# A change to a kernel

A Trainium2 kernel in Tile. Each change is traced through the code before it is run; then its result is given, and at the end why.

## The reference

~~~python
import math
import jax, jax.numpy as jnp
from jax import lax
import numpy as np
D_MODEL = 1024
BATCH = 1
SEQ = 512
DEPTH = 1
HEAD_DIM = 64
SWA_HEADS = 8
SWA_KV_HEADS = 2
SWA_GROUP = SWA_HEADS // SWA_KV_HEADS
WINDOW = 128
DIFF_HEADS = 4
DIFF_VDIM = 2 * HEAD_DIM
BLOCK = 128
D_FF = 2816
CONV_WIDTH = 3
RMS_EPS = 1e-6
NEG_INF = -1e30
SWA_Q = SWA_HEADS * HEAD_DIM
SWA_KV = SWA_KV_HEADS * HEAD_DIM
DIFF_QK = DIFF_HEADS * 2 * HEAD_DIM
DIFF_V = DIFF_HEADS * DIFF_VDIM
IN_COLS = SWA_Q + 2 * SWA_KV + 2 * DIFF_QK + DIFF_V + 2 * D_MODEL
kernel_name = "hybrid_swa_sink_diffattn_alibi_convffn_adaln"
def _rmsnorm(x, g):
    xf = x.astype(jnp.float32)
    y = xf * lax.rsqrt(jnp.mean(xf * xf, axis=-1, keepdims=True) + RMS_EPS)
    return (y * g.astype(jnp.float32)).astype(x.dtype)
def _alibi_slopes(n):
    return jnp.array([2.0 ** (-8.0 * (i + 1) / n) for i in range(n)], dtype=jnp.float32)
def _sliding_window_attention(q, k, v, sinks, slopes):
    b, s, _, d = q.shape
    nb = s // BLOCK
    qb = q.reshape(b, nb, BLOCK, SWA_KV_HEADS, SWA_GROUP, d)
    def with_prev(t):
        tb = t.reshape(b, nb, BLOCK, SWA_KV_HEADS, d)
        prev = jnp.concatenate([jnp.zeros_like(tb[:, :1]), tb[:, :-1]], axis=1)
        return jnp.concatenate([prev, tb], axis=2)
    kb, vb = with_prev(k), with_prev(v)
    scores = jnp.einsum('bnqkgd,bnskd->bnkgqs', qb, kb).astype(jnp.float32) * (d ** -0.5)
    qi = jnp.arange(BLOCK)[:, None]
    kj = jnp.arange(2 * BLOCK)[None, :]
    delta = qi + BLOCK - kj
    key_pos = jnp.arange(nb)[:, None, None] * BLOCK - BLOCK + kj[None]
    valid = (delta >= 0) & (delta < WINDOW) & (key_pos >= 0)
    bias = -slopes[:, :, None, None] * delta.astype(jnp.float32)
    scores = jnp.where(valid[None, :, None, None], scores + bias, NEG_INF)
    sink = jnp.broadcast_to(sinks.astype(jnp.float32).reshape(SWA_KV_HEADS, SWA_GROUP, 1, 1),
                            scores.shape[:-1] + (1,))
    probs = jax.nn.softmax(jnp.concatenate([scores, sink], axis=-1), axis=-1)[..., :-1]
    out = jnp.einsum('bnkgqs,bnskd->bnqkgd', probs.astype(v.dtype), vb)
    return out.reshape(b, s, SWA_HEADS * d)
def _diff_attention(q, k, v, lam, lam_init, subln_g, slopes):
    b, s = q.shape[:2]
    nb = s // BLOCK
    qb = jnp.moveaxis(q.reshape(b, nb, BLOCK, DIFF_HEADS, 2, HEAD_DIM), 1, 0)
    key_pos = jnp.arange(s)
    scale = HEAD_DIM ** -0.5
    def block_fn(args):
        qblk, n = args
        scores = jnp.einsum('bqhmd,bshmd->bhmqs', qblk, k).astype(jnp.float32) * scale
        q_pos = n * BLOCK + jnp.arange(BLOCK)
        delta = q_pos[:, None] - key_pos[None, :]
        scores = scores - slopes[:, None, None, None] * delta.astype(jnp.float32)
        scores = jnp.where(delta >= 0, scores, NEG_INF)
        p = jax.nn.softmax(scores, axis=-1)
        a = p[:, :, 0] - lam * p[:, :, 1]
        return jnp.einsum('bhqs,bshe->bqhe', a.astype(v.dtype), v)
    out = lax.map(block_fn, (qb, jnp.arange(nb)))
    out = jnp.moveaxis(out, 0, 1).reshape(b, s, DIFF_HEADS, DIFF_VDIM)
    out = _rmsnorm(out, subln_g) * (1.0 - lam_init)
    return out.reshape(b, s, DIFF_V)
def _conv_ffn(h, w_up, conv_w, conv_b, w_down):
    u = h @ w_up
    a, g = jnp.split(u, 2, axis=-1)
    s = a.shape[1]
    ap = jnp.pad(a, ((0, 0), (CONV_WIDTH - 1, 0), (0, 0)))
    a = ap[:, 0:s] * conv_w[0] + ap[:, 1:s + 1] * conv_w[1] + ap[:, 2:s + 2] * conv_w[2] + conv_b
    return (jax.nn.gelu(a, approximate=False) * g) @ w_down
def setup_inputs(seed: int = 0) -> dict:
    key = jax.random.key(seed)
    ks = jax.random.split(key, 20)
    nrm = lambda k, shape, s: jax.random.normal(k, shape, jnp.float32) * s
    D = D_MODEL
    return {
        "x": nrm(ks[0], (BATCH, SEQ, D), 1.0),
        "c": nrm(ks[1], (BATCH, D), 1.0),
        "w_ada": nrm(ks[2], (DEPTH, D, 6 * D), 0.5 * D ** -0.5),
        "b_ada": nrm(ks[3], (DEPTH, 6 * D), 0.02),
        "norm1_g": 1.0 + nrm(ks[4], (DEPTH, D), 0.02),
        "w_in": nrm(ks[5], (DEPTH, D, IN_COLS), D ** -0.5),
        "swa_sinks": nrm(ks[6], (DEPTH, SWA_HEADS), 1.0),
        "diff_lambda": nrm(ks[7], (DEPTH, 4, HEAD_DIM), 0.1),
        "diff_subln_g": 1.0 + nrm(ks[8], (DEPTH, DIFF_VDIM), 0.02),
        "w_branch_swa": nrm(ks[9], (DEPTH, SWA_Q, D), SWA_Q ** -0.5),
        "w_branch_diff": nrm(ks[10], (DEPTH, DIFF_V, D), DIFF_V ** -0.5),
        "w_out": nrm(ks[11], (DEPTH, D, D), D ** -0.5),
        "norm2_g": 1.0 + nrm(ks[12], (DEPTH, D), 0.02),
        "w_up": nrm(ks[13], (DEPTH, D, 2 * D_FF), D ** -0.5),
        "conv_w": nrm(ks[14], (DEPTH, CONV_WIDTH, D_FF), CONV_WIDTH ** -0.5),
        "conv_b": nrm(ks[15], (DEPTH, D_FF), 0.02),
        "w_down": nrm(ks[16], (DEPTH, D_FF, D), D_FF ** -0.5),
        "final_g": 1.0 + nrm(ks[17], (D,), 0.02),
    }
def reference(x, c, w_ada, b_ada, norm1_g, w_in, swa_sinks, diff_lambda, diff_subln_g,
              w_branch_swa, w_branch_diff, w_out, norm2_g, w_up, conv_w, conv_b, w_down, final_g):
    b, s, _ = x.shape
    sizes = [SWA_Q, SWA_KV, SWA_KV, DIFF_QK, DIFF_QK, DIFF_V, D_MODEL, D_MODEL]
    points = [int(p) for p in np.cumsum(sizes)[:-1]]
    slopes_swa = _alibi_slopes(SWA_HEADS).reshape(SWA_KV_HEADS, SWA_GROUP)
    slopes_diff = _alibi_slopes(DIFF_HEADS)
    cs = jax.nn.silu(c)
    for l in range(DEPTH):
        mod = cs @ w_ada[l] + b_ada[l]
        shift1, scale1, gate1, shift2, scale2, gate2 = [m[:, None, :] for m in jnp.split(mod, 6, axis=-1)]
        h = _rmsnorm(x, norm1_g[l]) * (1.0 + scale1) + shift1
        proj = h @ w_in[l]
        qa, ka, va, qd, kd, vd, ga, gd = jnp.split(proj, points, axis=-1)
        out_a = _sliding_window_attention(
            qa.reshape(b, s, SWA_HEADS, HEAD_DIM),
            ka.reshape(b, s, SWA_KV_HEADS, HEAD_DIM),
            va.reshape(b, s, SWA_KV_HEADS, HEAD_DIM),
            swa_sinks[l], slopes_swa)
        lam_init = 0.8 - 0.6 * math.exp(-0.3 * l)
        lp = diff_lambda[l].astype(jnp.float32)
        lam = jnp.exp(jnp.sum(lp[0] * lp[1])) - jnp.exp(jnp.sum(lp[2] * lp[3])) + lam_init
        out_d = _diff_attention(
            qd.reshape(b, s, DIFF_HEADS, 2, HEAD_DIM),
            kd.reshape(b, s, DIFF_HEADS, 2, HEAD_DIM),
            vd.reshape(b, s, DIFF_HEADS, DIFF_VDIM),
            lam, lam_init, diff_subln_g[l], slopes_diff)
        merged = (jax.nn.sigmoid(ga) * (out_a @ w_branch_swa[l])
                  + jax.nn.sigmoid(gd) * (out_d @ w_branch_diff[l]))
        x = x + gate1 * (merged @ w_out[l])
        h2 = _rmsnorm(x, norm2_g[l]) * (1.0 + scale2) + shift2
        x = x + gate2 * _conv_ffn(h2, w_up[l], conv_w[l], conv_b[l], w_down[l])
    return _rmsnorm(x, final_g)
_drawn_inputs = setup_inputs
def setup_inputs(seed=0):
    import zlib
    import numpy as np
    out = dict(_drawn_inputs(seed))
    spreads = {}
    factors = {'norm1_g': 8.0,
     'swa_sinks': 100.505,
     'diff_lambda': 3.973,
     'diff_subln_g': 27.309,
     'norm2_g': 8.0,
     'conv_b': 22.233,
     'final_g': 24.826}
    for name, (base, spread) in spreads.items():
        noise = np.random.default_rng([zlib.crc32(name.encode()), seed]).standard_normal(out[name].shape)
        drawn = base * np.exp(spread * noise) if base else spread * noise
        out[name] = __import__('jax').numpy.asarray(drawn.astype(out[name].dtype))
    for name, factor in factors.items():
        out[name] = (out[name] * factor).astype(out[name].dtype)
    return out
~~~

## The kernel

This version passes the check below. Parts that the changes do not touch are left out, as marked.

~~~python
from contextlib import ExitStack
import concourse.bass as bass
import concourse.tile as tile
from concourse import mybir
from concourse.masks import make_identity
from concourse._compat import with_exitstack
F32 = mybir.dt.float32
F32R = mybir.dt.float32r
AF = mybir.ActivationFunctionType
ALU = mybir.AluOpType
PSUM = bass.MemoryType.PSUM
P = 128
D = 1024
S = 512
KT = D // P
NT = S // P
DFF = 2816
FT = DFF // P
EPS = 1e-6
NEG = -1e30
LAM_INIT = 0.2
SWA_PAIRS = 4
DIFF_HEADS = 4
WB = 3
HP = 100000
ST = 6
ADA_LAG = 1
ADA_EVERY = 8
# ... lines 29 to 34 stand in the diff
SWA_FILL = (2, 2, 5, 2, 2, 2, 2, 3)
DIFF_FILL = (3, 2, 4, 2)
WARM_FIRST = 3
WARM_EARLY = 5
WARM = 8
COL_KA = 512
COL_VA = 640
COL_QD = 768
COL_KD = 1280
COL_VD = 1792
COL_GA = 2304
COL_GD = 3328
@with_exitstack
def kernel_body(
    ctx: ExitStack,
    tc: tile.TileContext,
    x: bass.AP,
    c: bass.AP,
    w_ada: bass.AP,
    b_ada: bass.AP,
    norm1_g: bass.AP,
    w_in: bass.AP,
    swa_sinks: bass.AP,
    diff_lambda: bass.AP,
    diff_subln_g: bass.AP,
    w_branch_swa: bass.AP,
    w_branch_diff: bass.AP,
    w_out: bass.AP,
    norm2_g: bass.AP,
    w_up: bass.AP,
    conv_w: bass.AP,
    conv_b: bass.AP,
    w_down: bass.AP,
    final_g: bass.AP,
    out: bass.AP,
):
    nc = tc.nc
    xd, wada, win, wout, wup, wdown = x[0], w_ada[0], w_in[0], w_out[0], w_up[0], w_down[0]
    wba, wbd, od = w_branch_swa[0], w_branch_diff[0], out[0]
    def pool(name, bufs=1, space=None, stack=ctx):
        kw = {} if space is None else {"space": space}
        return stack.enter_context(tc.tile_pool(name=name, bufs=bufs, reuse_waits="tile", **kw))
    cpool = pool("const")
    big = pool("big")
    wp = pool("w")
    ps = pool("ps", space=PSUM)
    def bank(tag, bufs, shape, name, dt=F32):
        return ps.tile(shape, dt, tag=tag, bufs=bufs, name=name)
    def fbank(name):
        return bank("f", 2, [P, S], name)
    def sbank(name, shape=(P, S)):
        return bank("s", 3, list(shape), name)
    def tbank(name, shape=(P, S)):
        return bank("t", 2, list(shape), name)
    def vbank(name):
        return bank("v", 1, [P, S], name)
    def raw_tile(shape, name):
        return wp.tile(shape, F32, tag="raw", bufs=4, name=name)
    splits = []
    def split_pair(raw, shape, name):
        hi = wp.tile(shape, F32R, tag="whi", bufs=WB, name=name + "_h")
        lo = wp.tile(shape, F32R, tag="wlo", bufs=WB, name=name + "_l")
        splits.append(split(hi, lo, raw))
        return hi, lo
    def split(hi, lo, src):
        cast = nc.scalar.copy(hi, src)
        return cast, nc.vector.tensor_sub(lo, src, hi.bitcast(F32))
    def mm3(o, lh, ll, rh, rl, start, stop):
        nc.tensor.matmul(o, lh, rh, start=start, stop=False)
        nc.tensor.matmul(o, lh, rl, start=False, stop=False)
        nc.tensor.matmul(o, ll, rh, start=False, stop=stop)
    def mm3_rows(groups):
        for a, b, start, stop in ((0, 0, True, False), (0, 1, False, False), (1, 0, False, True)):
            for o, lhs, rhs in groups:
                nc.tensor.matmul(o, lhs[a], rhs[b], start=start, stop=stop)
    ones = cpool.tile([P, P], F32, name="ones")
    nc.gpsimd.memset(ones, 1.0)
    ident = cpool.tile([P, P], F32, name="ident")
    make_identity(nc, ident)
    warm = cpool.tile([P, 1], F32, name="warm")
# ... lines 115 to 140 left out
    acc6 = {i: (fbank, sbank, vbank)[(0, 0, 1, 2, 1, 1)[i]](f"a{i}") for i in DONE}
    ones4 = ones.unsqueeze(1).to_broadcast([P, 4, P])
    def keep_warm(n):
        while n:
# ... lines 145 to 208 left out
    pc8 = tbank("pc8", (P, 8))
# ... lines 210 to 216 left out
    pc = tbank("pc", (P, NR))
# ... lines 218 to 225 left out
    ac, mods, wts = {}, {}, {}
    def ac_first(gi, b):
        a = pp.tile([P, 2, P], F32, tag=f"ac{b}", bufs=2, name=f"ac{gi}_{b}")
# ... lines 229 to 233 left out
        ac.setdefault(gi, {})[b] = a
    def ac_ops(gi, low):
# ... lines 236 to 239 left out
        for n, kk in enumerate(order):
            if gi == 1 and n == 2:
                low()
            a = ac[gi][kk % 2]
            nc.vector.scalar_tensor_tensor(a, aw[:, :, kk], cs[:, kk : kk + 1], a, ALU.mult, ALU.add)
        nc.vector.tensor_add(ac[gi][0], ac[gi][0], ac[gi][1])
# ... lines 246 to 256 left out
    def early_mod(gi):
        pa = tbank(f"pa{gi}", (P, 2, P))
        direct(pa, 0, gi, (6, 7))
        return pa
    def reduce_mod(gi, early=None):
        pa = early or tbank(f"pa{gi}", (P, 2, P))
        for j in range(2):
            if early:
                if j:
                    direct(pa, 1, gi, (6, 7))
                nc.tensor.matmul(pa[:, j], ac[gi][0][:, j], ones, start=False, stop=True)
            else:
                nc.tensor.matmul(pa[:, j, 0:1], ac[gi][0][:, j], ones[:, 0:1], start=True, stop=True)
        return pa
    def finish_mod(k, pa):
        m = pp.tile([P, 16], F32, tag="mod", bufs=3, name=f"mod{k}")
        last = nc.vector.scalar_tensor_tensor(
# ... lines 274 to 280 left out
        return last
# ... lines 282 to 307 left out
    def h_turn(k):
        pts[k] = tbank(f"xt{k}")
# ... lines 310 to 312 left out
        hf = pp.tile([P, S], F32, tag="hf", bufs=2, name=f"hf{k}")
# ... lines 314 to 320 left out
    def mm_k(k, part):
        wh, wl = wts[k]
        last = k == KT - 1
        if part == (2 if last else 1):
            return
        for i in DONE:
            for p in (1, 2) if last and part else (0, 1) if part == 0 and not last else (part,):
                lhs, rhs = ((wh, hTh), (wl, hTh), (wh, hTl))[p]
                nc.tensor.matmul(
                    acc6[i], lhs[:, i * P : (i + 1) * P], rhs[k], start=k == 0 and p == 0, stop=last and p == 2
# ... lines 331 to 343 left out
    pts[0] = tbank("xt0")
# ... lines 345 to 348 left out
    pa0 = tbank("pa0", (P, 2, P))
# ... lines 350 to 401 left out
            if gi and gi + 2 < KT:
                ac_first(gi + 2, 1)
                ac_first(gi + 2, 0)
            if gi:
                h_turn(gi + 1)
            last_mod = finish_mod(gi + 1, pa)
            if gi:
                split_lo(gi + 1, 0)
                split_lo(gi + 1, 1)
            h_tile(gi + 1)
        mm_k(gi, 2)
    man.close()
    p1.close()
    at = ExitStack()
    ap = pool("att", stack=at)
    qa = big.tile([P, 4, 2, S], F32R, tag="qa", name="qa")
    ka = big.tile([P, 2, S], F32R, tag="kvA", name="ka")
    va = big.tile([P, 4, P], F32, tag="kvB", name="va")
    outa = [big.tile([P, 4, S], F32R, tag=f"out{g}", name=f"outa{g}") for g in "hl"]
    def evac(hi, lo, src, scale=None):
        if scale is None:
            nc.scalar.copy(hi, src)
            nc.vector.tensor_sub(lo, src, hi.bitcast(F32))
        else:
            nc.scalar.activation(hi, src, AF.Copy, scale=scale)
            return nc.vector.scalar_tensor_tensor(lo, src, scale, hi.bitcast(F32), ALU.mult, ALU.subtract)
    def evac_q(i):
        return evac(qa[:, i, 0], qa[:, i, 1], acc6[i], qsc[:, i : i + 1])
    evac_q(0)
    evac(ka[:, 0], ka[:, 1], acc6[4])
    evac_q(2)
    vT = ap.tile([P, S], F32, tag="tmp", bufs=2, name="vaT")
    nc.scalar.copy(vT, acc6[5])
    read_q1 = evac_q(1)
    def turn_va():
        pv = tbank("pva")
        for t in range(NT):
            nc.tensor.transpose(pv[:, t * P : (t + 1) * P], vT[:, t * P : (t + 1) * P], ident)
        nc.scalar.copy(va, pv.rearrange("p (t d) -> p t d", t=NT))
    pcv = tbank("pcv", (P, 88))
    nc.tensor.transpose(pcv, crow, ident[:88, :88])
    cv = cpool.tile([P, P], F32, name="cv")
    nc.vector.tensor_copy(cv[:, :88], pcv)
    def load_cols(src, col, name):
        r = raw_tile([P, KT, P], name)
        nc.sync.dma_start(r, src[:, col : col + P].rearrange("(a p) n -> p a n", p=P))
        return split_pair(r, [P, KT, P], name)
    def proj(o, wts, rh, rl, sl=slice(0, S)):
        wh, wl = wts
        for k in range(KT):
            mm3(o[:, sl], wh[:, k], wl[:, k], rh[:, k, sl], rl[:, k, sl], k == 0, k == KT - 1)
    man = ExitStack()
    man.enter_context(tc.manual_schedule(engines={nc.tensor.engine}))
    units, loaded, later = [], [], []
    current, tick = [], [0]
    def prefetch():
        while units and len(loaded) < 2:
            load, run = units.pop(0)
            loaded.append((load(), run))
    def fill(n):
        for _ in range(n):
            if not current:
                prefetch()
                if loaded:
                    wts, run = loaded.pop(0)
                    current.append(run(wts))
                    if tick[0]:
                        prefetch()
            if tick[0] == 7:
                prefetch()
            if current:
                try:
                    next(current[0])
                except StopIteration:
                    current.clear()
            for e in list(later):
                e[0] -= 1
                if e[0] <= 0:
                    later.remove(e)
                    e[1]()
# ... lines 482 to 489 stand in the diff
            mm3(o, wh[:, k, cl], wl[:, k, cl], rhs[0][k0 + k], rhs[1][k0 + k], k == 0, k == nk - 1)
            if k < nk - 1:
                yield
    hT = (hTh, hTl)
    class Pair:
        pass
    def swa_scores(i, blocks):
        if 0 in blocks:
            c = pairs[i] = Pair()
            c.mx, c.nm, c.lsum, c.es = (
                ap.tile([P, 2, NT], F32, tag=t, bufs=2, name=f"{t}{i}") for t in ("mx", "nm", "lsum", "es")
            )
            c.sb = [ap.tile([P, 2, P], F32, tag="st0", bufs=2, name=f"st{i}_0")]
            c.sb += [ap.tile([P, 2, 256], F32, tag="st", bufs=ST, name=f"st{i}_{n}") for n in range(1, NT)]
            c.pT = []
        c = pairs[i]
        sps = {
            (g, j): vbank(f"sw{i}_{g}_{j}").rearrange("p (a q) -> p a q", a=2)
            if len(blocks) == NT and (g, j) == (1, 1) else sbank(f"sw{i}_{g}_{j}", (P, 2, 256))
            for g in sorted({n // 2 for n in blocks}) for j in range(2)
        }
        for n in blocks:
            w = P if n == 0 else 2 * P
            k0 = max(0, n - 1) * P
            qs, ks = slice(n * P, (n + 1) * P), slice(k0, k0 + w)
            mm3_rows([
                (
                    sps[n // 2, j][:, n % 2, :w],
                    [qa[64 * j : 64 * j + 64, i, b, qs] for b in range(2)],
                    [ka[64 * j : 64 * j + 64, b, ks] for b in range(2)],
                )
                for j in range(2)
# ... lines 522 to 527 stand in the diff
                        c.sb[n][:, j, :w], sps[n // 2, j][:, n % 2, :w], dsw[:, 256 - w : 256], 1.0, -3e38, ALU.add, ALU.max,
                        c.mx[:, j, n : n + 1],
                    )
    def swa_softmax(i):
        with tc.high_priority(offset=HP):
            c = pairs[i]
            for j in range(2):
                h = i + 4 * j
                slope = 2.0 ** -(h + 1)
                nc.vector.tensor_scalar(c.nm[:, j], c.mx[:, j], -slope, nsink[:, h : h + 1], ALU.mult, ALU.min)
                nc.scalar.activation(c.es[:, j], c.nm[:, j], AF.Exp, bias=sink[:, h : h + 1])
                for n in range(NT):
                    w = P if n == 0 else 2 * P
                    nc.scalar.activation(
                        c.sb[n][:, j, :w], c.sb[n][:, j, :w], AF.Exp, bias=c.nm[:, j, n : n + 1], scale=slope,
                        accum_out=c.lsum[:, j, n : n + 1],
                    )
                nc.vector.tensor_add(c.lsum[:, j], c.lsum[:, j], c.es[:, j])
                nc.vector.reciprocal(c.lsum[:, j], c.lsum[:, j])
                for n in range(NT):
                    w = P if n == 0 else 2 * P
                    sb = c.sb[n][:, j, :w]
                    c.divided = nc.vector.tensor_scalar_mul(sb, sb, c.lsum[:, j, n : n + 1])
    def swa_transpose(i, j):
        c = pairs[i]
        pt = ap.tile([P, 1024], F32, tag="aTh" if j == 0 else "aTl", bufs=2, name=f"pT{i}_{j}")
        for b in range(2):
            wb = 512 if b == 0 else 384
            tp = tbank(f"tp{i}_{j}_{b}")
            for m in range(wb // P):
                kb, n = 2 * b + m // 2, 2 * b + m // 2 + m % 2
                off = (kb - max(0, n - 1)) * P
                nc.tensor.transpose(tp[:, m * P : (m + 1) * P], c.sb[n][:, j, off : off + P], ident)
            with tc.high_priority(offset=HP):
# ... lines 562 to 568 stand in the diff
                rows = slice(64 * j, 64 * j + 64)
                nc.tensor.matmul(
                    o[rows, kb * P : kb * P + w], va[:, kb, rows],
                    pairs[i].pT[j][:, kb * 256 : kb * 256 + w],
                    start=kb == 0, stop=kb == 3, tile_position=(0, 64 * j),
                )
        with tc.high_priority(offset=HP), tc.issue_after(pairs[3].divided.ins) if i == 2 else ExitStack():
            evac(outa[0][:, i], outa[1][:, i], o)
    heads = {}
    def add_head(h):
        def q(wts):
            t = heads[h] = ap.tile([P, 6, S], F32R, tag="qkv", bufs=2, name=f"qkv{h}")
            o = fbank(f"pq{h}")
            yield from steps(o, wts, hT, KT)
            evac(t[:, 0], t[:, 1], o, 2.0 ** (2 * h - 1))
        def k(wts):
            t = heads[h]
            o = fbank(f"pk{h}")
            yield from steps(o, wts, hT, KT)
            evac(t[:, 2], t[:, 3], o)
        def v(wts):
            t = heads[h]
            o = fbank(f"pw{h}")
            yield from steps(o, wts, hT, KT)
            vT = ap.tile([P, S], F32, tag="tmp", bufs=2, name=f"vT{h}")
            with tc.high_priority(offset=HP):
                nc.scalar.copy(vT, o)
            def turn():
                pv = tbank(f"pv{h}")
                for m in range(NT):
                    nc.tensor.transpose(pv[:, m * P : (m + 1) * P], vT[:, m * P : (m + 1) * P], ident)
                evac(t[:, 4], t[:, 5], pv)
            after(V_LAG, turn)
        for run, col in ((q, COL_QD), (k, COL_KD), (v, COL_VD)):
            units.append((lambda col=col: load_cols(win, col + h * P, f"w{col}_{h}"), run))
    AW = 384
    def diff_scores(*ss):
        ops = []
        for s in ss:
            h, n = divmod(s, NT)
            t = heads[h]
            w = (n + 1) * P
            if n == 0:
                firsts[h] = [sbank(f"sd{h}_{m}", (P, 2, 256)) for m in range(2)]
            sps = [
                firsts[h][m][:, n, :w] if n < 2 else (vbank if n + m == 4 else sbank)(f"sd{h}_{n}_{m}")[:, :w]
                for m in range(2)
            ]
            mm3_rows([
                (
                    sps[m],
                    [t[64 * m : 64 * m + 64, b, n * P : (n + 1) * P] for b in range(2)],
                    [t[64 * m : 64 * m + 64, 2 + b, :w] for b in range(2)],
                )
                for m in range(2)
            ])
            ops.append((s, sps, w))
        for s, sps, w in ops:
            h, n = divmod(s, NT)
            mx = ap.tile([P, 2], F32, tag="dmx", bufs=3, name=f"dmx{h}_{n}")
            pm = []
            for m in range(2):
                st = ap.tile([P, w], F32, tag="st", bufs=ST, name=f"sd{h}_{n}_{m}")
                with tc.high_priority(offset=HP):
                    nc.vector.tensor_tensor_reduce(
                        st, sps[m], ddf[:, 512 - w : 512], 1.0, -3e38, ALU.add, ALU.max, mx[:, m : m + 1]
                    )
                pm.append(st)
            scored[s] = mx, pm
    def diff_softmax(*ss):
        with tc.high_priority(offset=HP):
            for s in ss:
                nc.vector.tensor_scalar_mul(scored[s][0], scored[s][0], -(2.0 ** (-2 * (s // NT + 1))))
            behind = ExitStack()
            for s in ss:
                h, n = divmod(s, NT)
                slope = 2.0 ** (-2 * (h + 1))
                mx, pm = scored[s]
                lsum = ap.tile([P, 2], F32, tag="dls", bufs=3, name=f"dls{h}_{n}")
                for m in range(2):
                    exp = nc.scalar.activation(
                        pm[m], pm[m], AF.Exp, bias=mx[:, m : m + 1], scale=slope, accum_out=lsum[:, m : m + 1]
                    )
                nc.vector.reciprocal(lsum, lsum)
                nc.vector.tensor_mul(lsum[:, 1:2], lsum[:, 1:2], nlam)
                nc.vector.tensor_scalar_mul(pm[1], pm[1], lsum[:, 1:2])
                last = nc.vector.scalar_tensor_tensor(pm[0], pm[0], lsum[:, 0:1], pm[1], ALU.mult, ALU.add)
                probs[s] = pm[0]
                behind.enter_context(tc.issue_after(exp.ins))
                behind.enter_context(tc.issue_after(last.ins))
            behind.close()
    def diff_transpose(s):
        h, n = divmod(s, NT)
        if n == 0:
            aTs[h] = [ap.tile([P, 1664], F32R, tag=g, bufs=2, name=f"{g}{h}") for g in ("aTh", "aTl")]
        tp = tbank(f"td{h}_{n}")
        for k in range(n + 1):
            nc.tensor.transpose(tp[:, k * P : (k + 1) * P], probs[s][:, k * P : (k + 1) * P], ident)
        hi, lo = (a.rearrange("p (b q) -> p b q", q=P)[:, n : 4 * n + 1 : 3] for a in aTs[h])
        with tc.high_priority(offset=HP):
            evac(hi, lo, tp[:, : (n + 1) * P].rearrange("p (k q) -> p k q", q=P))
    def diff_values(h):
        t, (aTh, aTl) = heads[h], aTs[h]
        o = vbank(f"od{h}")
        for k in range(NT):
            q0 = k * P
            mm3(
                o[:, q0:], t[:, 4, k * P : (k + 1) * P], t[:, 5, k * P : (k + 1) * P],
                aTh[:, k * AW + q0 : k * AW + 512], aTl[:, k * AW + q0 : k * AW + 512],
                k == 0, k == NT - 1,
            )
        sq = ap.tile([P, S], F32, tag="tmp", bufs=2, name=f"sq{h}")
        of = ap.tile([P, S], F32, tag="of", bufs=2, name=f"of{h}")
        nc.scalar.activation(sq, o, AF.Square)
        nc.scalar.activation(of, o, AF.Copy, scale=sublnc)
        def stats():
            pss = tbank(f"pss{h}", (P, NT))
            for n in range(NT):
# ... lines 687 to 700 stand in the diff
        r = raw_tile([P, 2, S], f"ra{idx}{hf}_{k}")
        nc.sync.dma_start(r, wada[k * P : (k + 2) * P, c0 : c0 + S].rearrange("(a p) n -> p a n", p=P))
        return r
    def ada_rows():
        todo = [(idx, hf, k) for idx in range(4) for hf in range(2) for k in range(0, KT, 2)]
        r = ada_load(*todo[0])
        yield
        for (idx, hf, k), job in zip(todo, todo[1:] + [None]):
            nxt = ada_load(*job) if job else None
            if k == 0:
                ac = big.tile([P, S], F32, tag=("sq2", "g2b1")[hf], name=f"arow{idx}{hf}")
            if idx == 0 and hf == 1 and k in ROW_BEHIND:
                hold = tc.issue_after(pairs[sorted(pairs)[ROW_BEHIND[k]]].divided.ins)
# ... lines 714 to 720 stand in the diff
                    if k + a == 0:
                        nc.vector.tensor_scalar_mul(ac, r[:, a], cc)
# ... lines 723 to 729 stand in the diff
    def ada_spread(idx, hf, ac):
        pr = tbank(f"pr{idx}{hf}", (P, P))
        for g in range(4):
            gs = slice(32 * g, 32 * g + 32)
            nc.tensor.matmul(
                pr[gs], ones[:, gs], ac[:, g * P : (g + 1) * P], start=True, stop=True, tile_position=(0, 32 * g)
            )
        row = big.tile([P, P], F32, tag="g2b0", name=f"row{idx}{hf}")
        with tc.high_priority(offset=HP):
            spread.append(nc.scalar.copy(row, pr))
        nc.gpsimd.dma_start(
            mod_rows[idx, hf * S : (hf + 1) * S].rearrange("(g n) -> g n", g=4), row[0:P:32]
        )
    pair_w = {}
    def add_gate_a(j):
        def gate(wts):
            o = fbank(f"pga{j}")
            yield from steps(o, wts, hT, KT)
            nc.scalar.activation(ta[:, j], o, AF.Tanh, scale=0.5)
        def load():
            if j % 2 == 0:
                r = raw_tile([P, 4, 2 * P], f"wba{j}")
                for a in range(2):
                    nc.sync.dma_start(
                        r[64 * a : 64 * a + 64],
                        wba[256 * a : 256 * a + 256, j * P : (j + 2) * P].rearrange("(i p) n -> p i n", p=64),
                    )
                with tc.issue_after(spread[-1].ins) if j == 0 else ExitStack():
                    pair_w["a"] = split_pair(r, [P, 4, 2 * P], f"wba{j}")
            return pair_w["a"]
        def branch(wts):
            o = fbank(f"pA{j}")
            rhs = [[outa[b][:, k] for k in range(4)] for b in range(2)]
            yield from steps(o, wts, rhs, 4, cl=slice(j % 2 * P, j % 2 * P + P))
            nc.vector.scalar_tensor_tensor(ta[:, j], ta[:, j], 1.0, o, ALU.add, ALU.mult)
        units.append((lambda: load_cols(win, COL_GA + j * P, f"wga{j}"), gate))
        units.append((load, branch))
    pairs, firsts, scored, probs, aTs = {}, {}, {}, {}, {}
    ada = ada_rows()
    add_head(0)
    add_head(1)
    with tc.issue_after(last_mod.ins):
        prefetch()
    fill(SWA_FILL[0])
    swa_scores(0, (0, 1))
    with tc.issue_after(pairs[0].last.ins):
        fill(SWA_FILL[1])
        swa_scores(0, (2, 3))
    with tc.issue_after(pairs[0].last.ins):
        swa_softmax(0)
        fill(1)
        evac_q(3)
        turn_va()
        fill(SWA_FILL[2] - 1)
    for i in range(SWA_PAIRS):
# ... lines 785 to 790 stand in the diff
        swa_transpose(i, 1)
        fill(SWA_FILL[5])
# ... lines 793 to 803 stand in the diff
        add_gate_a(j)
    diff_scores(0, 1)
    diff_softmax(0, 1)
    fill(DIFF_FILL[0])
    for s in range(4 * DIFF_HEADS):
        h, n = divmod(s, NT)
        if n == 0 and 0 < h < 3:
            add_head(h + 1)
        elif s == 12:
            add_gate_a(2)
            add_gate_a(3)
# ... lines 815 to 823 stand in the diff
            fill(DIFF_FILL[3])
# ... lines 825 to 830 stand in the diff
    at.close()
    bp = pool("mlp")
    def gpart(i, shape, name, dt=F32):
        return bp.tile(shape, dt, tag=f"gT{i}", name=name)
    mg = [[bp.tile([P, 2, S], F32R, tag="gx", bufs=5, name=f"mg{i}{b}") for b in "hl"] for i in range(2)]
    mg += [[bp.tile([P, 2, S], F32R, tag="gx", bufs=5, name="mg2h"), bp.tile([P, 2, S], F32R, tag="y", name="mg2l")]]
    mg += [[bp.tile([P, 2, S], F32R, tag="fgb", name="mg3h"), gpart(5, [P, 2, S], "mg3l", F32R)]]
    mgh, mgl = ([mg[k // 2][b][:, k % 2] for k in range(KT)] for b in range(2))
    tdall = gpart(2, [P, 3, S], "tdall")
    tds = {}
    def add_gate_d(j):
        def gate(wts):
            o = fbank(f"pgd{j}")
            yield from steps(o, wts, hT, KT)
            tds[j] = tdall[:, j % 3]
            nc.scalar.activation(tds[j], o, AF.Tanh, scale=0.5)
        units.append((lambda: load_cols(win, COL_GD + j * P, f"wgd{j}"), gate))
    def add_merge(j):
        def load():
            if j % 2 == 0:
                r = raw_tile([P, 4, 2 * P], f"wbd{j}")
                nc.sync.dma_start(r, wbd[:, j * P : (j + 2) * P].rearrange("(i p) n -> p i n", p=P))
                wb = gpart(3, [P, 2, 4, 2 * P], f"wbd{j}", F32R)
                wh, wl = wb[:, 0], wb[:, 1]
                split(wh, wl, r)
                pair_w["d"] = wh, wl
            return pair_w["d"]
        def branch(wts):
            o = sbank(f"pB{j}")
            rhs = [[outd[b][:, k] for k in range(4)] for b in range(2)]
            yield from steps(o, wts, rhs, 4, cl=slice(j % 2 * P, j % 2 * P + P))
            td = tds[j]
            nc.vector.scalar_tensor_tensor(td, td, 1.0, o, ALU.add, ALU.mult)
            nc.vector.tensor_add(td, td, ta[:, j])
            split(mgh[j], mgl[j], td)
        units.append((load, branch))
    for j in range(KT):
        add_gate_d(j)
        if j:
            add_merge(j - 1)
    add_merge(KT - 1)
    while units or loaded or current or later:
        fill(1)
    for _ in ada:
        fill(1)
    while later:
        fill(1)
    man.close()
    def brow(dst, src):
        nc.gpsimd.dma_start(dst, src.partition_broadcast(P))
    TAIL = 3
    xnp = [gpart(i, [P, 2, D], f"xn{i}") for i in range(2)]
    g1b = gpart(4, [P, D], "g1b")
    g1bias = xnp[0][:, 0]
    brow(g1b, mod_rows[0])
    brow(g1bias, b_ada[0, 2 * D : 3 * D])
    nc.vector.tensor_add(g1b, g1b, g1bias)
    nc.vector.tensor_scalar_mul(g1b, g1b, 0.5)
    m2 = bp.tile([40, P], F32, name="m2")
    nc.gpsimd.dma_start(m2[0:16, :], mod_rows[1:3].rearrange("r (a p) -> (r a) p", p=P))
    nc.gpsimd.dma_start(m2[16:32, :], b_ada[0, 3 * D : 5 * D].rearrange("(a p) -> a p", p=P))
    nc.gpsimd.dma_start(m2[32:40, :], norm2_g[0].rearrange("(a p) -> a p", p=P))
    pm2 = tbank("pm2", (P, 40))
    nc.tensor.transpose(pm2, m2, ident[:40, :40])
    c2 = bp.tile([P, 40], F32, name="c2")
    nc.vector.tensor_copy(c2, pm2)
    nc.vector.tensor_add(c2[:, 0:16], c2[:, 0:16], c2[:, 16:32])
    s2c, a2c = c2[:, 0:8], c2[:, 8:16]
    nc.vector.scalar_tensor_tensor(a2c, a2c, 1.0, c2[:, 32:40], ALU.add, ALU.mult)
    nc.vector.tensor_scalar_mul(a2c, a2c, -0.5)
    x1 = big.tile([P, NT, D], F32, tag="qa", name="x1")
    for t in range(NT):
        nc.sync.dma_start(x1[:, t], xd[t * P : (t + 1) * P, :])
    def eight(name):
        return [
            [tbank(name + "0"), tbank(name + "1")],
            [fbank(name + "2"), fbank(name + "3")],
            [sbank(name + "4"), sbank(name + "5")],
            [sbank(name + "6"), vbank(name + "7")],
        ]
# ... lines 911 to 946 left out
    def add_and_stat(acc, dst, x, wpool, name):
        ss = []
        for hf in range(2):
# ... lines 950 to 956 left out
            ss.append(s1)
# ... lines 958 to 976 left out
    def load_a(J, h):
        R[J, "a1%d" % (h + 1)] = load_raw(raw_tile([P, 4, 256], f"wa{J}_{h}"), [(J, 0, h)])
# ... lines 979 to 988 left out
    def cast_w(J, name):
        W[J, name] = [
            wp.tile([P, 4, 256], F32R, tag=g, bufs=WB, name=f"{name}_{J}_{g}") for g in ("whi", "wlo")
# ... lines 992 to 1013 left out
    with tc.issue_after(splits[-3][0].ins), tc.issue_after(splits[-3][1].ins):
        prep(0, "m5", (m5w[:, 0], m5w[:, 1]))
    with tc.issue_after(first_low[1].ins):
# ... lines 1017 to 1023 left out
    bU1 = [sbank("up4"), vbank("up5")]
# ... lines 1025 to 1030 left out
    def psum(J, name):
        if name in ("m5", "p3"):
            b, h = bV, J % 2
        elif name == "p2":
# ... lines 1035 to 1064 left out
    def behind(J, name):
# ... lines 1066 to 1071 left out
        for u in range(2):
# ... lines 1073 to 1075 left out
            elif name == "m5":
                nc.scalar.copy(g2[:, u], o[u])
            elif name == "m6":
                nc.scalar.copy(a[:, u, hi], o[u])
            elif name == "p2":
                nc.vector.tensor_add(a[:, u, lo], a[:, u, lo], o[u])
            elif name == "m7":
                nc.vector.scalar_tensor_tensor(g2[:, u], g2[:, u], -1.0, o[u], ALU.mult, ALU.subtract)
            elif name == "p3":
                nc.vector.tensor_add(a[:, u, hi], a[:, u, hi], o[u])
            elif name == "p4":
                nc.vector.scalar_tensor_tensor(cc[:, lo], o[u], -1.0, cc[:, lo], ALU.mult, ALU.mult)
            elif name == "c22":
# ... lines 1089 to 1094 left out
        for hf in hfs:
# ... lines 1096 to 1098 left out
        for hf in hfs:
# ... lines 1100 to 1106 left out
        for hf in hfs:
# ... lines 1108 to 1123 left out
    def turn2(t, g):
        tp = tbank(f"th{t}_{g}", (P, 2, 256))
# ... lines 1126 to 1139 left out
    def early(g, part):
# ... lines 1141 to 1144 left out
        elif part == "vec":
            mod_one(src, tps[g], g, 1, True)
        elif part == "hi":
# ... lines 1148 to 1157 left out
    last = range(KT - TAIL, KT)
# ... lines 1159 to 1168 left out
    for k in last:
# ... lines 1170 to 1176 left out
    for k in last:
# ... lines 1178 to 1185 left out
    for k in last:
# ... lines 1187 to 1189 left out
    out_step(3, last[0], (0,))
    tps = {g: turn2(0, g) for g in (0, 1)}
    for k in last[1:]:
        out_step(3, k, (0,))
    for k in last:
# ... lines 1195 to 1250 left out
    bV += [tbank("up6"), tbank("up7")]
# ... lines 1252 to 1354 left out
    for x in range(2):
        prep(*ahead.pop(0))
    rows_at = {30: 0, 37: 1, 44: 2}
    for i, (J, name) in enumerate(slots):
# ... lines 1359 to 1364 left out
        while loads and loads[0][0] <= J + 1:
            loads.pop(0)[1]()
# ... lines 1367 to 1386 left out
        if ahead:
            prep(*ahead.pop(0))
# ... lines 1389 to 1437 left out
    first = {"m1", "m5", "m6", "m7"}
# ... lines 1439 to 1456 left out
    def after_pass(name):
# ... lines 1458 to 1462 left out
        elif name == "m6":
# ... lines 1464 to 1471 left out
        elif name == "m7":
# ... lines 1473 to 1486 left out
        elif name == "p3":
# ... lines 1488 to 1498 left out
        elif name == "p2":
# ... lines 1500 to 1512 left out
    def last_square(u, sl=slice(0, S)):
        sq = big.tile([P, S], F32, tag="sq2", name=f"sqe{u}_{sl.start}")
        s1 = bp.tile([P, 1], F32, tag="ss2", bufs=8, name=f"sse{u}_{sl.start}")
# ... lines 1516 to 1570 left out
    def prepare(i, g):
        name, _, w_of, a_of, add, extra = passes[i]
# ... lines 1573 to 1585 left out
    def multiply(i, g, u, sl=slice(0, S), own=None, fresh=False):
# ... lines 1587 to 1590 left out
        for q in range(n):
            first_mm = q == 0 and (fresh or name in first and g == 0)
            bank2 = own or bank2
            last_mm = g == len(grp) - 1 and q == n - 1
            for x, (a, b) in enumerate(((ah, wh), (ah, wl), (al, wh))):
                nc.tensor.matmul(
                    bank2[u][:, sl], a[:, q, cu], b[:, q, sl], start=first_mm and x == 0, stop=last_mm and x == 2,
                    skip_group_check=name not in first,
# ... lines 1599 to 1603 left out
    for i in range(len(passes)):
        for g in range(NG):
            prepare(i, g)
            for _ in range(EACH.get(i, (0,) * NG)[g]):
# ... lines 1608 to 1618 left out
        else:
            tasks = after_pass(passes[i][0])
            if i < 2:
                for _ in tasks:
# ... lines 1623 to 1628 left out
def kernel(**inputs):
# ... lines 1630 to 1634 left out
    for name in _INS:
        a = _np.ascontiguousarray(inputs[name])
        arrays[f"in_{name}_dram"] = a
        args.append(nc.dram_tensor(f"in_{name}_dram", a.shape, mybir.dt.from_np(a.dtype), kind="ExternalInput").ap())
    for i, (shape, dtype) in enumerate(_OUTS):
        dt = mybir.dt.from_np(_np.dtype(dtype))
        args.append(nc.dram_tensor(f"out_{i}_dram", shape, dt, kind="ExternalOutput").ap())
# ... lines 1642 to 1645 left out
~~~

## The check

Each version is built for the chip and then run in the instruction-level simulator with its race detector on. The run must end, and the outputs must be finite and agree with the reference within bounds. A version can fail by a data race, a semaphore race, a deadlock, NaN or inf, wrong values, a read of memory that it has not written, or a refusal by the build. The simulator fills memory that was never written with NaN and refuses most reads of bytes that still belong to an earlier tile. Tile gives a tile its slot at its first write; tiles of one tag take their slots in the order in which the code first writes them, while other ready work may be reordered; a deadlock over slots is found when the kernel is built. The race detector takes semaphore waits and drains, with what follows from them, as order. Queue order serves between TensorE's matmuls and transposes, except in the row-tile case below; on another engine it does not order a compute instruction's write after an earlier compute instruction's read, whatever the distance. It also counts as data races, when nothing orders them, two engines on one PSUM bank and 32-partition quadrant, reads included; two matmuls from different row tiles of one tiling mode into one bank and quadrant; and two Pool instructions in which different Q7 cores both read or both write the same 16 partitions, the cores being counted from each operand's start partition. A wait on an engine's compute instruction covers its earlier compute instructions. Most reads of SBUF or PSUM bytes last written under another tensor's name are refused, padding included.

## Change 1, to the kernel above

~~~diff
--- before.py
+++ after.py
@@ -29,6 +29,7 @@
 ADA_EASY = 20
 ROW_BEHIND = {0: -3, 4: -2}
 ADA_START = 4
+ROW_BESIDE = 180
 V_LAG = 13
 STAT_LAG = 10
 NORM_LAG = 16
@@ -482,8 +483,13 @@
             tick[0] += 1
             if tick[0] >= ADA_START and tick[0] % ADA_EVERY == 0:
                 next(ada, None)
+    beside = {"row": [], "sum": [], "norm": []}
     def after(n, fn):
         later.append([n, fn])
+    def flush(*kinds):
+        for kind in kinds:
+            while beside[kind]:
+                beside[kind].pop(0)()
     def steps(o, wts, rhs, nk, k0=0, cl=slice(0, P)):
         wh, wl = wts
         for k in range(nk):
@@ -522,6 +528,8 @@
             ])
         for n in blocks:
             w = P if n == 0 else 2 * P
+            if n == 2:
+                c.first = c.last
             for j in range(2):
                 with tc.high_priority(offset=HP):
                     c.last = nc.vector.tensor_tensor_reduce(
@@ -562,7 +570,7 @@
                 c.copied = nc.scalar.copy(pt[:, b * 512 : b * 512 + wb], tp[:, :wb])
         c.pT.append(pt)
     def swa_values(i):
-        o = vbank(f"oa{i}")
+        o = vbank(f"oa{i}") if i == 2 else tbank(f"oa{i}")
         for kb in (0, 2, 1, 3):
             w = P if kb == 3 else 2 * P
             for j in range(2):
@@ -687,14 +695,20 @@
                 nc.tensor.matmul(pss[:, n : n + 1], sq[:, n * P : (n + 1) * P], ones[:, 0:1], start=True, stop=True)
             rs = ap.tile([P, NT], F32, tag="drs", bufs=2, name=f"drs{h}")
             rstd_m2(rs, pss, NT, P, ap)
-            def spread():
+            def turn_norm():
                 rb = tbank(f"rb{h}")
                 for n in range(NT):
                     nc.tensor.transpose(rb[:, n * P : (n + 1) * P], rs[:, n : n + 1].to_broadcast([P, P]), ident)
                 nc.vector.tensor_mul(of, of, rb)
                 split(outd[0][:, h], outd[1][:, h], of)
-            after(NORM_LAG, spread)
-        after(STAT_LAG, stats)
+            if h < 3:
+                beside["norm"].append(turn_norm)
+            else:
+                after(NORM_LAG, turn_norm)
+        if h < 3:
+            beside["sum"].append(stats)
+        else:
+            after(STAT_LAG, stats)
     mod_rows = tc.dram_tile([4, D], F32, name="mod_rows")
     def ada_load(idx, hf, k):
         c0 = (2 + idx) * D + hf * S
@@ -714,7 +728,7 @@
             elif tick[0] > ADA_EASY:
                 hold = tc.high_priority(offset=HP // 2)
             else:
-                hold = tc.issue_after(read_q1.ins)
+                hold = tc.issue_after(pairs[0].first.ins)
             with hold:
                 for a in range(2):
                     cc = cs[:, k + a : k + a + 1]
@@ -723,7 +737,11 @@
                     else:
                         nc.vector.scalar_tensor_tensor(ac, r[:, a], cc, ac, ALU.mult, ALU.add)
             if k == KT - 2:
-                after(ADA_LAG, lambda idx=idx, hf=hf, ac=ac: ada_spread(idx, hf, ac))
+                row = lambda idx=idx, hf=hf, ac=ac: ada_spread(idx, hf, ac)
+                if tick[0] < ROW_BESIDE:
+                    beside["row"].append(row)
+                else:
+                    after(ADA_LAG, row)
             r = nxt
             yield
     spread = []
@@ -785,6 +803,9 @@
         more = i + 1 < SWA_PAIRS
         fill(SWA_FILL[3])
         if more:
+            flush("row")
+            if i:
+                swa_values(i - 1)
             swa_scores(i + 1, range(NT))
         swa_transpose(i, 0)
         fill(SWA_FILL[4])
@@ -793,11 +814,12 @@
         if more:
             with tc.issue_after(pairs[i].copied.ins):
                 swa_softmax(i + 1)
-        fill(SWA_FILL[6])
-        swa_values(i)
-        fill(SWA_FILL[7])
+        fill(SWA_FILL[6] + SWA_FILL[7])
     while units or loaded or current:
         fill(1)
+    flush("row")
+    swa_values(2)
+    swa_values(3)
     outd = [big.tile([P, 4, S], F32R, tag=f"kv{x}", name=f"outd{x}") for x in "AB"]
     ta = big.tile([P, KT, S], F32, tag="qa", name="ta")
     for j in range(2):
@@ -815,9 +837,17 @@
         fill(DIFF_FILL[1])
         nxt = (s + 1, s + 2) if n % 2 and s < 15 else ()
         if nxt:
+            flush("row")
             diff_scores(*nxt)
+        if n == 1:
+            diff_transpose(s)
         fill(DIFF_FILL[2])
-        diff_transpose(s)
+        if n == 2:
+            flush("sum")
+        elif n == 0:
+            flush("norm")
+        if n != 1:
+            diff_transpose(s)
         diff_softmax(*nxt)
         if n == 0 and h:
             diff_values(h - 1)
@@ -825,6 +855,7 @@
     for j in range(4, KT):
         add_gate_a(j)
     fill(4)
+    flush("norm")
     diff_values(DIFF_HEADS - 1)
     while units or loaded or current:
         fill(1)
~~~

### Trace

1. The hunks, in order.
 - `ROW_BESIDE = 180` is a new constant.
 - `beside` and `flush(*kinds)` are a new deferral list and its runner.
 - `c.first = c.last` at `n == 2` keeps the reduce of block 1.
 - `swa_values` takes its bank from tag `t` (2 slots) except for i = 2, which stays on `v`.
 - `stats` and `turn_norm` (was `spread`) go to `beside` for h < 3; they use tags `tmp`, `of`, `drs`, `t`.
 - The early hold is `pairs[0].first.ins` instead of `read_q1.ins`.
 - `ada_spread` goes to `beside["row"]` when `tick[0] < ROW_BESIDE`, else to `after`; it reads `ac` (tags `sq2`, `g2b1`, 1 slot each) and writes `mod_rows`.
 - The SWA loop flushes rows and runs `swa_values(i - 1)` before the next scores; values 2 and 3 run after the loop.
 - The diff loop flushes rows before `diff_scores`, moves `diff_transpose` ahead of the fill for n == 1, and flushes `sum` at n == 2 and `norm` at n == 0. A final `flush("norm")` is added.

2. `c.first`: is it set before use? `swa_scores(0, (0, 1))` sets `c.last`, and `swa_scores(0, (2, 3))` sets `first` at tick 4. The first job of `ada_rows` that computes comes on the second `next`, at tick 16. The name exists by then, and the edge joins two VectorE instructions traced in that order. Closed by `tick[0] % ADA_EVERY == 0`.

3. Values on `t`: do slots or pT tiles lock up? `aTh` and `aTl` have 2 slots. Values(0) is issued at i = 1 before `swa_transpose(1, ...)`, values(1) at i = 2 before transpose(2). pT2 needs pT0 released (values(0), earlier in TensorE order), and pT3 needs pT1 (values(1), earlier). Values 2 and 3 follow, with both pTs live in two slots. The two column tiles `(0, 64 * j)` share the row tile and write different quadrants, so their common bank is allowed. Accumulation `start=kb == 0` for each j clears bits on its own quadrants only, and the kb order 0, 2, 1, 3 puts the clear first. No fault.

4. Names written before `outd` and `ta` take over `kvA`, `kvB`, `qa`: values(2) and values(3) read `va` before `outd = [...]`. The hold `pairs[3].divided.ins` for i = 2 exists since `swa_softmax(3)` ran at i = 2. The `v` bank goes sw3_1_1, oa2, then sd0_3_1 in code order. Closed.

5. Ticks are needed for the row flushes. `tick[0] += 1` stands in the body of `for _ in range(n)`, so one tick is one fill. Before the SWA loop: 2 + 2 + 1 + 4 = 9. Each i adds 2 + 2 + 2 + 5 = 11, so tick 53 after four. Six head units take 8 fills each (7 yields, the eighth `next` ends the generator), 48 in all, so the `while units or loaded or current` loop adds none. Row flushes so far: ticks 11, 22, 33, 53. `fill(DIFF_FILL[0])` gives 56.

6. In the diff loop each s fills 2 + 4 = 6, and `fill(DIFF_FILL[3])`, indented under `if n == 0 and h:`, adds 2 at s = 4, 8, 12. Start of s = 4 is 80, of s = 8 is 106, of s = 12 is 132. A flush happens where `nxt` is non-empty, after the first 2 ticks of s = 1, 3, 5, 7, 9, 11, 13: ticks 64, 76, 90, 102, 116, 128, 142. At s = 15 `s < 15` is false, so `nxt` is `()` and there is no flush.

7. Rows: the first `next(ada)` at tick 8 only loads. Job j (from 1) runs at tick 8(j + 1). `k == KT - 2` holds at j = 4, 8, 12, ..., so rows complete at ticks 40, 72, 104, 136, 168, 200, 232, 264. The first four are flushed at 53, 76, 116 and 142. The same `ac` tag is next taken 40 ticks after a row completes, so none of these four holds its slot too long. `spread[-1]`, read by the load of branch 0, is filled by the flush at 53, before its unit is even queued.

8. Row five, tick 168: is it flushed? At the end of s = 15 the tick is 158, and `fill(4)` gives 162. Then come `flush("norm")`, `diff_values(3)` and `while units or loaded or current: fill(1)`. Gates 4 to 7 were queued at 158 and need 4 x (8 + 4) = 48 fills, so this loop runs to about 206, through 168. There 168 < 180, so the closure is appended to `beside["row"]`. After tick 142 the printed code has no `flush("row")`: the closing flush names only `"norm"`, and the later loops `for _ in ada` and `while later` empty only the generator and `later`.
 Could the tick count be off by enough? The last row flush would have to come 26 ticks later. Even with DIFF_FILL[3] taken on every s, the ten further trips among s = 0 to 12 would put that flush at 162, still before 168. The finding stands.

9. What is lost: job 20 is the fourth of (idx 2, hf 0). Its `ada_spread` would write `mod_rows[2, 0:512]`; no other printed line writes those bytes. Rows at 200 and beyond go through `after(ADA_LAG, row)`, so `mod_rows[2, 512:]` and row 3 are written. The reader is `nc.gpsimd.dma_start(m2[0:16, :], mod_rows[1:3]...)`: 16 rows of 128, of which m2 rows 8 to 11 come from the 512 unwritten floats. Then `nc.tensor.transpose(pm2, m2, ...)` would carry them into the first four scale columns, `c2[:, 8:12]`. The DMA itself meets the unwritten bytes first.

10. Attention statistics, briefly. `sum` for h = 0, 1, 2 is appended at s = 4, 8, 12 and flushed at s = 6, 10, 14. `norm` for 0 and 1 is flushed at s = 8 and 12, and for 2 at the closing `flush("norm")`. `of` (2 slots): of0 is finished before of2 is written. `drs` likewise. `tmp`: sq0 is read at s = 6 before sq1 at s = 8. None is lost, since each kind has a flush behind it.

11. The moved `diff_transpose(s)` for n == 1 reads `probs[s]`, set by the softmax of the previous odd step (or the opening one for s = 1). `aTs[h]` was made at n == 0. Closed by `probs[s] = pm[0]`.

12. Weighing: the dropped row spread is certain on every schedule, because it is decided while the code is traced. Slots, banks and accumulation groups show no earlier fault. The forecast is a read of `mod_rows[2, 0:512]`, DRAM that was never written, met by the DMA into `m2`. If the simulator lets that copy pass, the same fault would surface as NaN instead.

Verdict before the run: it reads memory that it has not written, or goes out of bounds (chance of passing: 6 in 100).

### Result

The version produced NaN or inf.

~~~text
NonfiniteError: mod_rows_697 has 512 nan elements, 25%
~~~

## Trying a fix

Steps 8 and 9 found this. The 512 NaN elements of `mod_rows` are the 512 floats whose spread at tick 168 was never flushed; 25% fits the 2048 floats that `mod_rows[1:3]` reads. The threshold must lie above 136 and at most 168.

~~~diff
--- before.py
+++ after.py
@@ -30,5 +30,5 @@
 ROW_BEHIND = {0: -3, 4: -2}
 ADA_START = 4
-ROW_BESIDE = 180
+ROW_BESIDE = 150
 V_LAG = 13
 STAT_LAG = 10
~~~

Rows at ticks 40, 72, 104 and 136 keep the new placement and are flushed by 142. The row at 168 now goes through `after(ADA_LAG, row)` and runs in the next fill, as before the change, well before tick 208 takes its `sq2` slot again. No tile is added. What remains is a bank fault in the regrouped values and statistics that the NaN hid; none shows in the printed code. Chance of passing: 86 in 100.

The patched version passed the check.

The run confirms the new threshold; the patched version was not run on a chip. It cures the fault and gives up only row five's deferral. "must lie above 136" is false: at 136 or less the row of tick 136 would go to `after`, drained too. "No tile is added" overlooks that the failing version never made `pr20` and `row20`. A closing `flush("row")` would guard against changed fill counts, if it stood after the last such append and before a later row takes the same `ac` slot or `mod_rows` is read; beside the closing `flush("norm")`, at tick 162, it would miss the row of tick 168 under the threshold 180.

## Why change 1 failed

The deciding rule comes from the code: each deferred closure needs a later flush of its kind. The NaN fill is the simulator's. Before the change, `after(ADA_LAG, ...)` protected every row, since `while later: fill(1)` drained what was left. A chip would be harmed too (not run): no instruction sends those values, so the first four scale columns (`c2[:, 8:12]`) would come from whatever DRAM held.

The trace in hindsight. The missing bytes and the reading DMA were right. The forecast called it a read of unwritten memory, while the check reported NaN in `mod_rows`, a manifestation that step 12 named as its alternative. Steps 5 to 8 decided it, and their tick counts hold when recounted. The first result bears out that the third, fourth and sixth rows (ticks 104, 136 and 200) were written, since these fill the other 1536 of the 2048 elements of `mod_rows[1:3]`. The message says nothing of the first two rows, which `mod_rows[0]` holds, nor of the rows at 232 and 264. The position of `fill(DIFF_FILL[3])` is printed, directly after `diff_values(h - 1)`, so the bound in step 8 was only a cross-check. The pass of the patched version shows no second fault behind the first.

To carry over. When work moves from a queue that is drained at the end to a list flushed at chosen points, count the tick of each append against the last flush of that kind, and compare any threshold constant with that tick.
